# A change to a kernel

A Trainium2 kernel in Tile for eight cores. Each change is traced through the code before it is run; then its result is given, and at the end why.

## The inputs

From the reference program:

~~~python
D_MODEL = 1024
BATCH = 1
SEQ = 256
DEPTH = 2
GRID_W = 64
HEAD_DIM = 64
BRANCH_WIDTH = 512
N_BRANCHES = 4
FOURIER_GROUPS = 8
FOURIER_GROUP_DIM = BRANCH_WIDTH // FOURIER_GROUPS
GQA_Q_HEADS = 8
GQA_KV_HEADS = 2
MLSTM_HEADS = 4
MLSTM_HEAD_DIM = BRANCH_WIDTH // MLSTM_HEADS
MLSTM_CHUNK = 128
DIFF_HEADS = 4
DIFF_QK_DIM = 64
DIFF_V_DIM = 2 * DIFF_QK_DIM
REL_BUCKETS = 32
REL_MAX_DIST = 128
Q_BLOCK = 128
D_FF = 2816
CONV_W = 3
ROPE_BASE = 10000.0
EPS = 1e-6
A_W = BRANCH_WIDTH
B_Q_W = GQA_Q_HEADS * HEAD_DIM
B_KV_W = GQA_KV_HEADS * HEAD_DIM
C_W = BRANCH_WIDTH
C_GATE_W = 4 * MLSTM_HEADS
D_QK_W = DIFF_HEADS * 2 * DIFF_QK_DIM
D_V_W = DIFF_HEADS * DIFF_V_DIM
GATE_W = N_BRANCHES * D_MODEL
SPLIT_WIDTHS = (A_W, B_Q_W, B_KV_W, B_KV_W, C_W, C_W, C_W, C_W, C_GATE_W, D_QK_W, D_QK_W, D_V_W, GATE_W)
IN_WIDTH = A_W + B_Q_W + 2 * B_KV_W + 4 * C_W + C_GATE_W + 2 * D_QK_W + D_V_W + GATE_W
kernel_name = 'hybrid_fourier_gqa_mlstm_diffattn_encoder'
def setup_float32(seed: int = 0) -> dict:
    key = jax.random.key(0)
    ks = jax.random.split(key, 17)
    nrm = lambda k, shape: jax.random.normal(k, shape, F32)
    gate_base = jnp.array([0.0, 3.0, 0.0, 3.0], F32)[None, :, None]
    return {
        'x': nrm(ks[0], (BATCH, SEQ, D_MODEL)),
        'norm_mix_g': 1.0 + 0.02 * nrm(ks[1], (DEPTH, D_MODEL)),
        'w_in': nrm(ks[2], (DEPTH, D_MODEL, IN_WIDTH)) * D_MODEL ** -0.5,
        'mlstm_gate_bias': gate_base + 0.1 * nrm(ks[3], (DEPTH, 4, MLSTM_HEADS)),
        'qk_norm_g': 1.0 + 0.02 * nrm(ks[4], (DEPTH, 2, HEAD_DIM)),
        'mlstm_norm_g': 1.0 + 0.02 * nrm(ks[5], (DEPTH, BRANCH_WIDTH)),
        'diff_lambda': 0.1 * nrm(ks[6], (DEPTH, 4, DIFF_QK_DIM)),
        'diff_norm_g': 1.0 + 0.02 * nrm(ks[7], (DEPTH, DIFF_V_DIM)),
        'rel_bias': 0.5 * nrm(ks[8], (REL_BUCKETS, DIFF_HEADS)),
        'w_branch': nrm(ks[9], (DEPTH, N_BRANCHES, BRANCH_WIDTH, D_MODEL)) * BRANCH_WIDTH ** -0.5,
        'w_out': nrm(ks[10], (DEPTH, D_MODEL, D_MODEL)) * D_MODEL ** -0.5,
        'norm_ffn_g': 1.0 + 0.02 * nrm(ks[11], (DEPTH, D_MODEL)),
        'w_up': nrm(ks[12], (DEPTH, D_MODEL, 2 * D_FF)) * D_MODEL ** -0.5,
        'conv_w': nrm(ks[13], (DEPTH, CONV_W, D_FF)) * CONV_W ** -0.5,
        'conv_b': 0.02 * nrm(ks[14], (DEPTH, D_FF)),
        'w_down': nrm(ks[15], (DEPTH, D_FF, D_MODEL)) * D_FF ** -0.5,
        'final_norm_g': 1.0 + 0.02 * nrm(ks[16], (D_MODEL,)),
    }
def setup_float32(seed=0):
    import zlib
    import numpy as np
    out = dict(_drawn_inputs(seed))
    spreads = {}
    factors = {'qk_norm_g': 8.0,
     'mlstm_norm_g': 6.618,
     'diff_norm_g': 4.496,
     'norm_ffn_g': 2.754,
     'conv_b': 3.888,
     'final_norm_g': 2.871}
    for name, (base, spread) in spreads.items():
        noise = np.random.default_rng([zlib.crc32(name.encode()), seed]).standard_normal(out[name].shape)
        drawn = base * np.exp(spread * noise) if base else spread * noise
        out[name] = __import__('jax').numpy.asarray(drawn.astype(out[name].dtype))
    for name, factor in factors.items():
        out[name] = (out[name] * factor).astype(out[name].dtype)
    return out
def setup_inputs():
    return {k: jnp.asarray(v).astype(jnp.bfloat16) for k, v in setup_float32(0).items()}
~~~

## The kernel

This version passes the check below. Parts that the changes do not touch are left out, as marked.

~~~python
import math
import ml_dtypes
import numpy as np
import concourse.bass as bass
from concourse import mybir
BF = mybir.dt.bfloat16
F32 = mybir.dt.float32
HF = mybir.dt.float16
AF = mybir.ActivationFunctionType
ALU = mybir.AluOpType
AX = mybir.AxisListType
GROUPS = [list(range(8))]
EPS = 1e-6
NB16 = ml_dtypes.bfloat16
LOG=[]
def input_shard_spec():
    eight = ("core_a", "core_b", "hbm")
    return {
        "w_branch": (None, None, None, eight),
        "w_out": (None, None, eight),
        "w_down": (None, eight, None),
        "conv_w": (None, None, eight),
        "conv_b": (None, eight),
    }
def _rel_bucket(rel):
    half, max_exact = 16, 8
    n = np.abs(rel)
    nf = np.maximum(n, 1).astype(np.float32)
    large = max_exact + (
        np.log(nf / np.float32(max_exact)).astype(np.float32)
        / np.float32(math.log(128 / max_exact)) * np.float32(half - max_exact)
    ).astype(np.int32)
    large = np.minimum(large, half - 1)
    return np.where(rel > 0, half, 0) + np.where(n < max_exact, n, large)
ORDER = (
# ... lines 36 to 38 left out
def _tables():
# ... lines 40 to 51 left out
    for c in range(2):
# ... lines 53 to 66 left out
        for u, (off, sc) in enumerate([(c * 128, 0.125), (c * 128, 0.125), (0, 1.0), (128, 1.0)]):
            rope[:, u, 0] = tc_[off:off + 128] * sc
            rope[:, u, 1] = ts_[off:off + 128] * sc
    hot = np.zeros((2, 32, 384), np.float32)
    for c in range(2):
        j = np.arange(384)
        hot[c, _rel_bucket(j - 127 - 128 * c), j] = 1.0
    return dict(eye=np.concatenate([e, e[::-1]], 1).astype(NB16), kb=kb.astype(NB16), kh=kh, hot=hot.astype(NB16))
def kernel(tc, ins, outs):
    nc = tc.nc
    V, S, T, P, D = nc.vector, nc.scalar, nc.tensor, nc.gpsimd, nc.sync
    tabs = {k: nc.inline_tensor(v, name="t_" + k) for k, v in _tables().items()}
    out = outs[0]
    ET = mybir.EngineType
    with (
        tc.sbuf_pool(name="cst", bufs=1) as cp,
        tc.sbuf_pool(name="wts", bufs=1) as wp,
        tc.sbuf_pool(name="act", bufs=1) as ap,
        tc.sbuf_pool(name="tmp", bufs=1) as tp,
        tc.tile_pool(name="dr", bufs=1, space=bass.MemoryType.DRAM) as dp,
        tc.psum_pool(name="psJ", bufs=4) as pj,
        tc.psum_pool(name="psC", bufs=2) as pc,
        tc.psum_pool(name="psD", bufs=1) as pd,
        tc.psum_pool(name="psB", bufs=1) as pb,
    ):
        def cload(shape, dt, name, src, eng):
            t = cp.tile(shape, dt, name=name)
            eng.dma_start(out=t[:], in_=src)
            return t
        X = cp.tile([128, 2, 1024], BF, name="X")
# ... lines 97 to 103 left out
        c = pid % 2
        kb = cload([128, 768], BF, "kb", tabs["kb"][bass.ds(c, 1)].rearrange("o p f -> (o p) f"), S)
        ident, J = eye[:, 0:128], eye[:, 128:256]
        MASK = kb[:, 0:512].rearrange("p (k f) -> p k f", k=2)
        gbias = cload([128, 2, 16], BF, "gbias", ins["mlstm_gate_bias"][:, :, :].rearrange("l a b -> l (a b)").partition_broadcast(128), S)
        kf = cp.tile([128, 512], F32, name="kf")
        identf, TU, TL, ONE = (kf[:, i * 128:(i + 1) * 128] for i in range(4))
        mh = cp.tile([128, 4], F32, name="mh")
        P.memset(mh[:], -0.5)
        ones = cp.tile([128, 1], BF, name="ones")
        P.memset(ones[:], 1.0)
        zt = cp.tile([128, 512], BF, name="zt")
        dm = cp.tile([128, 1], F32, name="dm")
        P.memset(dm[:], 0.0)
        AL = [cp.tile([128, 260], BF, name=f"AL{i}") for i in range(3)]
        for i in range(3):
            P.memset(AL[i][:, 0:2], 0.0)
            P.memset(AL[i][:, 258:260], 0.0)
        hot = cload([32, 384], BF, "hot", tabs["hot"][bass.ds(c, 1)].rearrange("o p f -> (o p) f"), P)
        rb = cload([32, 4], BF, "rb", ins["rel_bias"][:, :], P)
        kh = cload([128, 1408], HF, "kh", tabs["kh"][bass.ds(c, 1)].rearrange("o p f -> (o p) f"), P)
        identh, CD, SD = kh[:, 0:128], kh[:, 128:256], kh[:, 256:384]
        rope = kh[:, 896:1408].rearrange("p (u t d) -> p u t d", u=4, t=2)
        CS = kh[:, 384:896].rearrange("p (k f) -> p k f", k=2)
        prx = cp.tile([20, 128], BF, name="prx")
        P.dma_start(out=prx[16:18], in_=ins["mlstm_norm_g"][:, bass.ds(h * 128, 128)])
        P.dma_start(out=prx[18:20], in_=ins["diff_norm_g"][:, :])
        P.dma_start(out=prx[0:16], in_=ins["norm_ffn_g"][:, :].flatten().rearrange("(r p) -> r p", p=128))
        gb = cload([128, 2, 2, 64], BF, "gb", ins["qk_norm_g"][:, :, :].partition_broadcast(128), P)
        lamt = cload([128, 2, 4, 64], BF, "lamt", ins["diff_lambda"][:, :, :].partition_broadcast(128), P)
        crow = cp.tile([8, 352], BF, name="crow")
        P.dma_start(out=crow[0:6], in_=ins["conv_w"][:, :, :].rearrange("l t f -> (l t) f"))
        P.dma_start(out=crow[6:8], in_=ins["conv_b"][:, :])
        gfin = cload([128, 128], BF, "gfin", ins["final_norm_g"][bass.ds(pid * 128, 128)].partition_broadcast(128), P)
        loads, later = [], []
        def issue(dst, src, depth, gate=()):
            i = D.dma_start(out=dst, in_=src)
            for g in gate:
                tc.add_manual_dep(i.ins, g.ins.name,
                                  mybir.DependencyInfo(mybir.DependencyClass.Sync, mybir.DependencyReason.DATA), reason="pace")
            if depth is not None and len(loads) >= depth:
                tc.add_manual_dep(i.ins, loads[-depth].ins.name,
                                  mybir.DependencyInfo(mybir.DependencyClass.Sync, mybir.DependencyReason.DATA), reason="pace")
            loads.append(i)
        def load(dst, src, depth=None):
            if depth == 0:
                later.append((dst, src))
            else:
                issue(dst, src, depth)
        def pump(n, depth, gate=()):
            for k in range(min(n, len(later))):
                issue(*later.pop(0), depth, gate if k == 0 else ())
        W = [dict() for _ in range(2)]
        def wtile(l, name, shape):
            W[l][name] = wp.tile(shape, BF, name="wu" if name == "wu" else f"{name}{l}")
            return W[l][name]
        def load_cols(dst, l, col, n, depth, split):
            win = ins["w_in"][l].rearrange("(k p) n -> p k n", p=128)
            step = 8 // split
            for k in range(0, 8, step):
                load(dst[:, k:k + step], win[:, k:k + step, bass.ds(col, n)] if not isinstance(col, int) else win[:, k:k + step, col:col + n], depth)
        def load_proj(l, depth, split):
            hh = h * 128
# ... lines 167 to 169 left out
            def one(name, off):
                load_cols(wtile(l, name, [128, 8, 128])[:], l, hh + off, 128, depth, split)
# ... lines 172 to 183 left out
        def load_mix(l, depth, split):
            for n in GORD:
                load_cols(wtile(l, f"G{n}", [128, 8, 128])[:], l, pid * 128 + 4880 + n * 1024, 128, depth, split)
            src = ins["w_branch"][l].rearrange("n (k p) m -> p (n k) m", p=128)
            for n in GORD:
                load(wtile(l, f"M{n}", [128, 4, 128])[:], src[:, n * 4:(n + 1) * 4], depth)
        def load_wo(l, depth):
            wo = wtile(l, "wo", [128, 8, 128])
            src = ins["w_out"][l].rearrange("(k p) m -> p k m", p=128)
            for k in range(0, 8, 4):
                load(wo[:, k:k + 4], src[:, k:k + 4], depth)
        def load_ffn(l, depth):
            wu = wtile(l, "wu", [128, 8, 704])
            src = ins["w_up"][l].rearrange("(k p) n -> p k n", p=128)
            for s in range(2):
                for k in range(0, 8, 4):
                    load(wu[:, k:k + 4, s * 352:(s + 1) * 352], src[:, k:k + 4, bass.ds(pid * 352 + s * 2816, 352)], depth)
            wd = wtile(l, "wd", [128, 3, 1024])
            for i in range(2):
                load(wd[:, i], ins["w_down"][l, i * 128:(i + 1) * 128], depth)
            load(wd[0:96, 2], ins["w_down"][l, 256:352], depth)
        FILL = (6, 2, 3, 3, 2, 4)
        GORD, YORD = (2, 0, 3, 1), (2, 0, 3, 1)
# ... lines 207 to 213 left out
        def rsq(out_, in_, n):
            P.tensor_tensor(out=out_, in0=in_, in1=mh[:, 0:n], op=ALU.pow)
        mxg = cp.tile([128, 16], F32, name="mxg")
        prc = cp.tile([128, 20], F32, name="prc")
        ccv = cp.tile([128, 3, 8], F32, name="ccv")
        gown = cp.tile([128, 4], F32, name="gown")
        ghalf = cp.tile([128, 2], F32, name="ghalf")
        ropeg = [cp.tile([128, 4, 2, 64], F32, name=f"ropeg{l}") for l in range(2)]
        lam = cp.tile([128, 2], F32, name="lam")
        gbf = cp.tile([128, 2, 4], F32, name="gbf")
        hog = cp.tile([128, 2], F32, name="hog")
        dgn = cp.tile([128, 2], F32, name="dgn")
        biasF = cp.tile([128, 256], BF, name="biasF")
        dg = [[[cp.tile([128, 128], BF, name=f"dg{l}{t}{i}") for i in range(3)] for t in range(3)] for l in range(2)]
        lam_init = [0.8 - 0.6 * math.exp(-0.3 * l) for l in range(2)]
        st = {}
        def warm(func):
            j = tp.tile([128, 1], F32, name="warm")
            S.activation(out=j[:], in_=dm[:], func=func)
        def keep_warm(n):
            ps = pd.tile([128, 512], F32, name="d")
            for _ in range(n):
                T.matmul(ps[:], zt[:, 0:128], zt[:], start=True, stop=True)
        cur = {}
        def open_exchange(dsts):
            if "ctx" in cur:
                cur["ctx"].__exit__(None, None, None)
            cur["ctx"] = tc.collective(replica_groups=GROUPS, shared_outs=dsts, sems=len(dsts))
            cur["cc"] = cur["ctx"].__enter__()
            cur["free"] = list(cur["cc"].sems)
        def gather(pairs, **how):
            cc = cur["cc"]
            for pay, dst in pairs:
                sem = cur["free"].pop(0)
                inc = cc.remote_dma_broadcast_einops(dst, pay, remote_sem=sem, **(how or dict(repeat="R p f -> S p R f")))
                cc.wait_inc(sem, inc, acquire=[dst])
        def send_x(pss, c1, g1, base, baseg, dst, sall, xname, nm, fill):
            xn = ap.tile([128, 256], F32, name=xname)
            pays, sqs = [], []
            pq = pc.tile([128, 512], F32, name="c")[:, 0:2]
            for j in range(2):
                sl = slice(j * 128, (j + 1) * 128)
                ps = pss(j)
                pay = tp.tile([128, 128], HF, name=f"pay{j}")
                last = V.scalar_tensor_tensor(out=pay[:], in0=ps, scalar=g1, in1=baseg[:, sl], op0=ALU.mult, op1=ALU.add)
                V.scalar_tensor_tensor(out=xn[:, sl], in0=ps, scalar=c1, in1=base[:, sl], op0=ALU.mult, op1=ALU.add)
                sq = tp.tile([128, 128], BF, name=f"sqs{j}")
# ... lines 261 to 268 left out
                sqs.append(sq)
            keep_warm(fill)
            for j in range(2):
                T.matmul(pq[:, j:j + 1], sqs[j][:], ones[:, 0:1], start=True, stop=True)
            sp = tp.tile([128, 2], F32, name="sp")
            V.tensor_copy(out=sp[:], in_=pq)
            gather([(pays[0][:], dst[:, 0]), (pays[1][:], dst[:, 1]), (sp[:], sall[:])])
            return xn
        def rstd_cols(sall, ssq=None):
            if ssq is None:
                ssq = tp.tile([128, 2], F32, name="ssq")
                V.tensor_reduce(out=ssq[:], in_=sall[:].rearrange("p r j -> p j r"), axis=AX.X, op=ALU.add)
            ms = ap.tile([128, 2], F32, name="ms")
            V.tensor_scalar(out=ms[:], in0=ssq[:], scalar1=1.0 / 1024, scalar2=EPS, op0=ALU.mult, op1=ALU.add)
            rc = ap.tile([128, 2], F32, name="rc")
            rsq(rc[:], ms[:], 2)
            return ms, rc
        def rows_mm(rc):
            ps = pc.tile([128, 512], F32, name="c")[:, 0:256]
            for j in range(2):
                T.matmul(ps[:, j * 128:(j + 1) * 128], rc[:, j:j + 1].to_broadcast([128, 128]), identf, start=True, stop=True)
            return ps
        def normed(po, ps_of, nm, post):
            junk = tp.tile([128, 128], F32, name=nm + "jk")
            so = tp.tile([128, 1], F32, name=nm + "so")
            S.activation(out=junk[:], in_=po, func=AF.Square, accum_out=so[:])
            yield
            s2 = tp.tile([128, 1], F32, name=nm + "s2")
            V.tensor_scalar(out=s2[:], in0=so[:], scalar1=1.0 / 128, scalar2=EPS, op0=ALU.mult, op1=ALU.add)
            ro = tp.tile([128, 1], F32, name=nm + "ro")
            rsq(ro[:], s2[:], 1)
            yield
            ob = tp.tile([128, 128], HF, name=nm + "ob")
# ... lines 302 to 308 left out
        def softmax_exp(pss, nm):
            mx = [tp.tile([128, 1], F32, name=f"{nm}mx{i}") for i in range(2)]
            pr = [tp.tile([128, 256], HF, name=f"{nm}p{i}") for i in range(2)]
            sm = tp.tile([128, 2], F32, name=nm + "sm")
            for i in range(2):
                V.tensor_reduce(out=mx[i][:], in_=pss[i], axis=AX.X, op=ALU.max, negate=True)
                yield
                S.activation(out=pr[i][:], in_=pss[i], func=AF.Exp, bias=mx[i][:], accum_out=sm[:, i:i + 1])
                yield
            return pr, sm
        def feat(ps, wt, q):
            u = st["u"]
            uf = u[:].rearrange("p j k t -> p (j k t)")
            for k in range(8):
                r = uf[:, bass.ds(tcc * 1024 + k * 128, 128)] if q is None else u[:, :, k, :] if q == 2 else u[:, q, k, :]
                T.matmul(ps, wt[:, k, :], r, start=(k == 0), stop=(k == 7))
        def toks(ps, wt, j):
            u = st["u"]
            uf = u[:].rearrange("p j k t -> p (j k t)")
            for k in range(8):
                T.matmul(ps, u[:, j, k, :] if j is not None else uf[:, bass.ds(tcc * 1024 + k * 128, 128)], wt[:, k, :], start=(k == 0), stop=(k == 7))
        def pjt():
            return pj.tile([128, 512], F32, name="j")
        def gen_r(l):
            if l == 1:
                st["rc_ms"] = rstd_cols(st["sall"])
            yield
            ps = rows_mm(st["rc_ms"][1])
            yield
            R = ap.tile([128, 256], F32, name="R")
            S.copy(out=R[:], in_=ps)
            st["R"] = R
            yield
            warm(AF.Exp)
            yield
        def gen_c(l):
            w = W[l]
            psg = pc.tile([128, 512], F32, name="c")[:, 0:32].rearrange("p (j g) -> p j g", j=2)
# ... lines 347 to 350 left out
            gs4 = tp.tile([128, 2, 4], F32, name="gs4")
            for j in range(2):
                V.scalar_tensor_tensor(out=gs4[:, j, :].unsqueeze(2), in0=psg[:, j, :].rearrange("p (g h) -> p g h", h=4)[:, :, bass.ds(vh, 1)],
                                       scalar=rc[:, j:j + 1], in1=gbf[:, l, :].unsqueeze(2), op0=ALU.mult, op1=ALU.add)
            yield
            gi = gs4[:].rearrange("p j (d t) -> p t d j", t=2)
            sp = tp.tile([128, 2, 2], F32, name="spl")
            S.activation(out=sp[:], in_=gi[:, 1], func=AF.Softplus, scale=-1.0)
            yield
            pcu = pc.tile([128, 512], F32, name="c")[:, 0:4].rearrange("p (d j) -> p d j", d=2)
            pcf, spf = pcu.rearrange("p d j -> p (d j)"), sp[:].rearrange("p d j -> p (d j)")
            T.matmul(pcf[:, 0:2], TU, spf[:, 0:2], start=True, stop=False)
            T.matmul(pcf[:, 2:4], TL, spf[:, 2:4], start=False, stop=False)
            T.matmul(pcf[:, 1:3], ONE, spf[:, 0:4:3], start=False, stop=True)
            yield
            ac = tp.tile([128, 2, 2], F32, name="ac")
            V.tensor_tensor(out=ac[:], in0=gi[:, 0], in1=pcu, op=ALU.add)
            bq = tp.tile([128, 2], F32, name="bq")
            V.tensor_copy(out=bq[:].unsqueeze(2), in_=pcu[:, :, bass.ds(vc, 1)])
            yield
            psa = pc.tile([128, 512], F32, name="c")[:].rearrange("p (d s) -> p d s", d=2)
            for d in range(2):
                for j in range(2):
                    T.matmul(psa[:, d, j * 128:(j + 1) * 128], ac[:, d, j:j + 1].to_broadcast([128, 128]), identf, start=True, stop=True)
            yield
            am = tp.tile([128, 2, 256], F32, name="am")
            mx_ = tp.tile([128, 2], F32, name="mx_")
            nm = tp.tile([128, 2], F32, name="nm")
# ... lines 379 to 384 left out
            wgt = [tp.tile([128, 256], F32, name=f"wgt{i}") for i in range(2)]
# ... lines 386 to 389 left out
            fl = tp.tile([128, 2], F32, name="fl")
            V.tensor_tensor(out=fl[:], in0=nm[:], in1=bq[:], op=ALU.add)
            yield
            fle = tp.tile([128, 2], F32, name="fle")
            S.activation(out=fle[:], in_=fl[:], func=AF.Exp)
            yield
            pqk = pc.tile([128, 512], F32, name="c")[:, 0:256]
            T.matmul(pqk, st["QO"][:, 0, :], st["KC"][:], start=True, stop=True)
            yield
            tf = tp.tile([128, 2, 256], BF, name="tf")
            den = tp.tile([128, 2], F32, name="den")
# ... lines 401 to 404 left out
            dn = tp.tile([128, 2], F32, name="dn")
# ... lines 406 to 409 left out
            rd = tp.tile([128, 2], F32, name="rd")
            V.reciprocal(out=rd[:], in_=dn[:])
            yield
            dC = tp.tile([128, 2, 128], BF, name="dC")
# ... lines 414 to 416 left out
            pw = pc.tile([128, 512], F32, name="c")[:, 0:256]
# ... lines 418 to 421 left out
            wT = tp.tile([128, 2, 128], BF, name="cwT")
            V.tensor_copy(out=wT[:].rearrange("p a b -> p (a b)"), in_=pw)
            yield
            po = pc.tile([128, 512], F32, name="c")[:, 0:128]
# ... lines 426 to 428 left out
            yield from normed(po, lambda: pc.tile([128, 1024], HF, name="c")[:, 0:128], "c",
                              lambda pt: st["ylast"].append(V.tensor_tensor(out=st["yo"][2][:], in0=pt, in1=st["OG"][:], op=ALU.mult)))
        def gen_q(l):
# ... lines 432 to 436 left out
            KC = tp.tile([128, 256], HF, name="KC")
# ... lines 438 to 445 left out
            QO = tp.tile([128, 2, 128], HF, name="QO")
            V.tensor_tensor(out=QO[:], in0=psq[:, 0:256].rearrange("p (a b) -> p a b", a=2), in1=st["R"][:, bass.ds(vc * 128, 128)].unsqueeze(1).to_broadcast([128, 2, 128]), op=ALU.mult)
            st["QO"] = QO
            yield
        def gen_v(l):
# ... lines 451 to 456 left out
            VC = tp.tile([128, 2, 128], HF, name="VC")
# ... lines 458 to 461 left out
            so_ = tp.tile([128, 128], F32, name="so_")
            S.activation(out=so_[:], in_=st["QO"][:, 1, :], func=AF.Tanh, scale=0.5)
            yield
            OG = tp.tile([128, 128], F32, name="OG")
# ... lines 466 to 468 left out
        def gen_y():
            gather([(st["yo"][n][:], st["Y"][n][:]) for n in YORD])
            yield
        def gen_d(l):
# ... lines 473 to 479 left out
            R = st["R"]
            KD = tp.tile([128, 256], HF, name="KD")
            V.scalar_tensor_tensor(out=KD[:], in0=psk[:, 0:256], scalar=0.125, in1=R[:], op0=ALU.mult, op1=ALU.mult)
            yield
            QD = tp.tile([128, 128], HF, name="QD")
            V.tensor_tensor(out=QD[:], in0=psk[:, 256:384], in1=R[:, bass.ds(vc * 128, 128)], op=ALU.mult)
            yield
            pss = [pd.tile([128, 512], F32, name="d")[:, 0:256], pjt()[:, 0:256]]
            for m in range(2):
                T.matmul(pss[m], J, biasF[:], start=True, stop=False)
                T.matmul(pss[m], QD[m * 64:(m + 1) * 64, :], KD[m * 64:(m + 1) * 64, :], start=False, stop=True)
            yield
            pr, sm = yield from softmax_exp(pss, "d")
            ri = tp.tile([128, 2], F32, name="dri")
            V.reciprocal(out=ri[:], in_=sm[:])
            yield
            dD = tp.tile([128, 2, 128], HF, name="dD")
# ... lines 497 to 499 left out
            pw = pd.tile([128, 512], F32, name="d")[:, 0:256]
# ... lines 501 to 504 left out
            wT = tp.tile([128, 2, 128], HF, name="dwT")
            S.copy(out=wT[:].rearrange("p a b -> p (a b)"), in_=pw)
            yield
            po = pd.tile([128, 512], F32, name="d")[:, 0:128]
# ... lines 509 to 511 left out
            yield from normed(po, lambda: pd.tile([128, 1024], HF, name="d")[:, 0:128], "d",
                              lambda pt: st["ylast"].append(V.tensor_scalar(out=st["yo"][3][:], in0=pt, scalar1=dgn[:, l:l + 1], scalar2=None, op0=ALU.mult)))
        def gen_e(l):
            psv = pjt()[:, 0:256].rearrange("p (a b) -> p a b", a=2)
            for j in range(2):
                toks(psv[:, j, :], W[l]["Dv"][:], j)
                yield
            rc = st["rc_ms"][1]
            VD = tp.tile([128, 2, 128], HF, name="VD")
            st["VD"] = VD
            for j in range(2):
                S.activation(out=VD[:, j, :], in_=psv[:, j, :], func=AF.Copy, scale=rc[:, j:j + 1])
            yield
        def gen_b(l):
            w = W[l]
            ps = pb.tile([128, 512], F32, name="b")
            qk = ps[:, 0:256].rearrange("p (a b) -> p a b", a=4)
            kv = ps[:, 128:384].rearrange("p (t j b) -> p j t b", t=2, j=2)
            for j in range(2):
                toks(kv[:, j], w["Bkv"][:], j)
                yield
            toks(ps[:, 0:128], w["Bq"][:], None)
            yield
            sq = tp.tile([128, 4, 64], F32, name="sq")
            S.activation(out=sq[:], in_=qk, func=AF.Square)
            yield
            ms, rc = st["rc_ms"]
            em = tp.tile([128, 4], F32, name="em")
            V.tensor_scalar(out=em[:, 0:2], in0=ms[:, bass.ds(vc, 1)].to_broadcast([128, 2]), scalar1=EPS, scalar2=None, op0=ALU.mult)
            V.tensor_scalar(out=em[:, 2:4], in0=ms[:], scalar1=EPS, scalar2=None, op0=ALU.mult)
            yield
            rg = ropeg[l]
            ss = tp.tile([128, 4], F32, name="ss")
            V.tensor_reduce(out=ss[:], in_=sq[:], axis=AX.X, op=ALU.add)
            yield
            s2 = tp.tile([128, 4], F32, name="ss2")
            V.scalar_tensor_tensor(out=s2[:], in0=ss[:], scalar=1.0 / 64, in1=em[:], op0=ALU.mult, op1=ALU.add)
            rs = tp.tile([128, 4], F32, name="rs")
            rsq(rs[:], s2[:], 4)
            yield
            ra = tp.tile([128, 4, 64], F32, name="ra")
            V.tensor_tensor(out=ra[:], in0=qk, in1=rg[:, :, 0, :], op=ALU.mult)
            yield
            rb2 = tp.tile([128, 4, 64], F32, name="rb2")
            V.tensor_tensor(out=rb2[:, :, 0:32], in0=qk[:, :, 32:64], in1=rg[:, :, 1, 0:32], op=ALU.mult)
            V.tensor_tensor(out=rb2[:, :, 32:64], in0=qk[:, :, 0:32], in1=rg[:, :, 1, 32:64], op=ALU.mult)
            yield
            VB = tp.tile([128, 2, 64], HF, name="VB")
            for j in range(2):
                S.activation(out=VB[:, j, :], in_=ps[:, 256 + j * 64:320 + j * 64], func=AF.Copy, scale=rc[:, j:j + 1])
            yield
            V.tensor_tensor(out=ra[:], in0=ra[:], in1=rb2[:], op=ALU.add)
            yield
            qkb = tp.tile([128, 4, 64], HF, name="qkb")
            V.tensor_tensor(out=qkb[:], in0=ra[:], in1=rs[:].unsqueeze(2).to_broadcast([128, 4, 64]), op=ALU.mult)
            yield
            pt = pb.tile([64, 1024], HF, name="b")[:, 0:512].rearrange("p (a b) -> p a b", a=4)
            for i in range(4):
                T.transpose(pt[:, i, :], qkb[:, i, :], identh)
            yield
            qkT = tp.tile([64, 4, 128], HF, name="qkT")
            V.tensor_copy(out=qkT[:], in_=pt)
            yield
            pss = [pb.tile([128, 512], F32, name="b")[:, 0:256], pjt()[:, 0:256]]
            for i in range(2):
                T.matmul(pss[i], qkT[:, i, :], qkT[:, 2:4, :], start=True, stop=True)
            yield
            pr, sm = yield from softmax_exp(pss, "b")
            ri = tp.tile([128, 2], F32, name="bri")
            V.reciprocal(out=ri[:], in_=sm[:])
            yield
            dB = tp.tile([128, 2, 128], HF, name="dB")
            for i in range(2):
                V.tensor_scalar(out=dB[:, i, :], in0=identh, scalar1=ri[:, i:i + 1], scalar2=None, op0=ALU.mult)
            yield
            pw = pb.tile([128, 512], F32, name="b")
            for i in range(2):
                for j in range(2):
                    T.matmul(pw[:, (i * 2 + j) * 128:(i * 2 + j + 1) * 128], pr[i][:, j * 128:(j + 1) * 128], dB[:, i, :], start=True, stop=True)
            yield
            pT = tp.tile([128, 4, 128], HF, name="pT")
            S.copy(out=pT[:].rearrange("p a b -> p (a b)"), in_=pw[:])
            yield
            py = pb.tile([128, 512], F32, name="b")[:, 0:128]
            for i in range(2):
                for j in range(2):
                    T.matmul(py[i * 64:(i + 1) * 64, :], VB[:, j, :], pT[:, i * 2 + j, :], start=(j == 0), stop=(j == 1))
            yield
            st["ylast"].append(S.copy(out=st["yo"][1][:], in_=py))
            yield
        def gen_a(l):
            ps = pjt()[:, 0:256].rearrange("p (a b) -> p a b", a=2)
            for j in range(2):
                toks(ps[:, j, :], W[l]["A"][:], j)
                yield
            rc = st["rc_ms"][1]
            A_ = tp.tile([128, 2, 128], HF, name="A_")
            for j in range(2):
                S.activation(out=A_[:, j, :], in_=ps[:, j, :], func=AF.Copy, scale=rc[:, j:j + 1])
            yield
            ps = pjt()[:, 0:256]
            for j in range(2):
                T.matmul(ps, A_[:, j, :], CS[:, j, :], start=(j == 0), stop=(j == 1))
            yield
            p1 = tp.tile([128, 256], HF, name="p1")
            S.copy(out=p1[:], in_=ps)
            yield
            ps = pjt()[:, 0:128]
            T.matmul(ps, CD, p1[:, 0:128], start=True, stop=False)
            T.matmul(ps, SD, p1[:, 128:256], start=False, stop=True)
            yield
            st["ylast"].append(S.copy(out=st["yo"][0][:], in_=ps))
            yield
        def gen_g(l):
            st["th"] = [ap.tile([128, 256], HF, name=f"th{n}") for n in range(4)]
            for n in GORD:
                ps = pjt()[:, 0:256]
                feat(ps, W[l][f"G{n}"][:], 2)
                yield
                gs = tp.tile([128, 256], F32, name="gs", bufs=2)
                V.tensor_tensor(out=gs[:], in0=ps, in1=st["R"][:], op=ALU.mult)
                yield
                S.activation(out=st["th"][n][:], in_=gs[:], func=AF.Tanh, scale=0.5)
                yield
        def gen_f():
            while True:
                keep_warm(1)
                yield
        def gen_x(l):
            xg = tp.tile([128, 256], F32, name="xg")
            V.tensor_scalar(out=xg[:], in0=st["xr"][:], scalar1=gown[:, 2 + l:3 + l], scalar2=None, op0=ALU.mult)
            st["xg"] = xg
            yield
        def gen_m(l):
            acc = None
            for q, n in enumerate(YORD[:3]):
                ps = pjt()[:, 0:256]
                for k in range(4):
                    T.matmul(ps, W[l][f"M{n}"][:, k, :], st["Y"][n][:, 2 * k:2 * k + 2, :], start=(k == 0), stop=(k == 3))
                yield
                pr_ = tp.tile([128, 256], F32, name="gbp", bufs=2)
                V.scalar_tensor_tensor(out=pr_[:], in0=st["th"][n][:], scalar=1.0, in1=ps, op0=ALU.add, op1=ALU.mult)
                yield
                if acc is None:
                    acc = pr_
                else:
                    nacc = tp.tile([128, 256], F32, name="acc", bufs=2)
                    V.tensor_tensor(out=nacc[:], in0=acc[:], in1=pr_[:], op=ALU.add)
                    acc = nacc
                    yield
            n = YORD[3]
            st["mg"] = [tp.tile([128, 128], HF, name=f"mg{j}") for j in range(2)]
            for j in range(2):
                ps = pjt()[:, 0:128]
                for k in range(4):
                    T.matmul(ps, W[l][f"M{n}"][:, k, :], st["Y"][n][:, 2 * k + j, :], start=(k == 0), stop=(k == 3))
                yield
                pr_ = tp.tile([128, 128], F32, name=f"gbl{j}")
                V.scalar_tensor_tensor(out=pr_[:], in0=st["th"][n][:, j * 128:(j + 1) * 128], scalar=1.0, in1=ps, op0=ALU.add, op1=ALU.mult)
                yield
                V.tensor_tensor(out=st["mg"][j][:], in0=acc[:, j * 128:(j + 1) * 128], in1=pr_[:], op=ALU.add)
                yield
        def run(order, **gens):
            g = dict(gens)
            for k in order:
                n0=len(nc.cur_bb.bb.instructions); next(g[k]); ii=list(nc.cur_bb.bb.instructions); LOG.append((order is ORDER[1],k,[(i.name,str(i.engine),type(i).__name__) for i in ii[n0:]]))
        ctx = tc.manual_schedule(engines={ET.PE, ET.Activation, ET.DVE, ET.SP})
        ctx.__enter__()
        V.memset(zt[:], 0.0)
        keep_warm(13)
        vpid = V.partition_id()
        tpid = T.partition_id()
        vc = vpid % 2
        vh = vpid // 2
        tcc = tpid % 2
        ppt = pc.tile([128, 1024], BF, name="c")[:, 0:16]
        T.transpose(ppt, prm[:], ident[0:16, 0:16])
        V.tensor_copy(out=mxg[:], in_=ppt)
        u = ap.tile([128, 2, 8, 128], HF, name="um")
        ssq0 = tp.tile([128, 2], F32, name="ssq0")
        V.memset(ssq0[:], 0.0)
        for j in range(2):
            jk = tp.tile([128, 1024], BF, name="jkx")
            S.activation(out=jk[:], in_=X[:, j], func=AF.Square, accum_out=ssq0[:, j:j + 1])
        for g in range(4):
            pt = pj.tile([128, 1024], BF, name="j")[:, 0:512].rearrange("p (a b) -> p a b", a=2)
            for k in range(2):
                kk = g * 2 + k
                for j in range(2):
                    T.transpose(pt[:, k, j * 128:(j + 1) * 128], X[:, j, kk * 128:(kk + 1) * 128], ident)
                if g < 3:
                    V.tensor_scalar(out=u[:, :, kk, :], in0=pt[:, k].rearrange("p (j t) -> p j t", j=2), scalar1=mxg[:, kk:kk + 1], scalar2=None, op0=ALU.mult)
                else:
                    S.activation(out=u[:, :, kk, :], in_=pt[:, k].rearrange("p (j t) -> p j t", j=2), func=AF.Copy, scale=mxg[:, kk:kk + 1])
            keep_warm(1)
        hb = pd.tile([128, 512], F32, name="d")[0:4, 0:384]
        T.matmul(hb, rb[:], hot[:], start=True, stop=True)
        st["rc_ms"] = rstd_cols(None, ssq0)
        hbs = tp.tile([4, 384], BF, name="hbs")
        V.tensor_copy(out=hbs[:], in_=hb)
        hbd = dp.tile([4, 384], BF, name="hbd")
        P.dma_start(out=hbd[:], in_=hbs[:])
        P.dma_start(out=biasF[:], in_=bass.AP(tensor=hbd[:].tensor, offset=hbd[bass.ds(h, 1)].offset, ap=[[1, 128], [1, 256]]))
        V.tensor_copy(out=kf[:, 0:128], in_=ident)
        V.tensor_copy(out=kf[:, 128:384], in_=kb[:, 512:768])
        V.memset(ONE, 1.0)
        pt = pc.tile([128, 1024], BF, name="c")[:, 0:256]
        for j in range(2):
            T.transpose(pt[:, j * 128:(j + 1) * 128], X[:, j, bass.ds(tpid * 128, 128)], ident)
        xr = ap.tile([128, 256], F32, name="xr0")
        V.tensor_copy(out=xr[:], in_=pt)
        V.tensor_copy(out=gbf[:].unsqueeze(3), in_=gbias[:].rearrange("p l (g h) -> p l g h", h=4)[:, :, :, bass.ds(vh, 1)])
        warm(AF.Softplus)
        def set_rope(l):
            rg = ropeg[l]
            for u0, gi in ((0, 0), (2, 1)):
                V.tensor_tensor(out=rg[:, u0:u0 + 2, 0, :], in0=rope[:, u0:u0 + 2, 0, :],
                                in1=gb[:, l, gi:gi + 1, :].to_broadcast([128, 2, 64]), op=ALU.mult)
                V.tensor_tensor(out=rg[:, u0:u0 + 2, 1, 0:32], in0=rope[:, u0:u0 + 2, 1, 0:32],
                                in1=gb[:, l, gi:gi + 1, 32:64].to_broadcast([128, 2, 32]), op=ALU.mult)
                V.tensor_tensor(out=rg[:, u0:u0 + 2, 1, 32:64], in0=rope[:, u0:u0 + 2, 1, 32:64],
                                in1=gb[:, l, gi:gi + 1, 0:32].to_broadcast([128, 2, 32]), op=ALU.mult)
        def gen_setup():
            set_rope(0)
            yield
            ppt = pd.tile([128, 1024], BF, name="d")[:, 0:20]
            T.transpose(ppt, prx[:], ident[0:20, 0:20])
            yield
            V.tensor_copy(out=prc[:], in_=ppt)
            V.tensor_scalar(out=hog[:], in0=prc[:, 16:18], scalar1=0.5, scalar2=None, op0=ALU.mult)
            for l in range(2):
                V.tensor_scalar(out=dgn[:, l:l + 1], in0=prc[:, 18 + l:19 + l], scalar1=1.0 - lam_init[l], scalar2=None, op0=ALU.mult)
            yield
            lamp = tp.tile([128, 4, 64], F32, name="lamp")
            lv = lamt[:].rearrange("p l (a b) d -> p (l a) b d", b=2)
            V.tensor_tensor(out=lamp[:], in0=lv[:, :, 0, :], in1=lv[:, :, 1, :], op=ALU.mult)
            lams = tp.tile([128, 4], F32, name="lams")
            V.tensor_reduce(out=lams[:], in_=lamp[:], axis=AX.X, op=ALU.add)
            yield
            lame = tp.tile([128, 4], F32, name="lame")
            S.activation(out=lame[:], in_=lams[:], func=AF.Exp)
            yield
            for l in range(2):
                V.scalar_tensor_tensor(out=lam[:, l:l + 1], in0=lame[:, 2 * l + 1:2 * l + 2], scalar=-lam_init[l],
                                       in1=lame[:, 2 * l:2 * l + 1], op0=ALU.add, op1=ALU.subtract)
            yield
            ppt = pd.tile([128, 1024], BF, name="d")[:, 0:24]
            for i in range(3):
                m = 128 if i < 2 else 96
                T.transpose(ppt[0:m, i * 8:(i + 1) * 8], crow[:, i * 128:i * 128 + m], ident[0:8, 0:8])
                V.tensor_copy(out=ccv[0:m, i, :], in_=ppt[0:m, i * 8:(i + 1) * 8])
            for i in range(2):
                V.tensor_copy(out=gown[:, i:i + 1], in_=mxg[:, bass.ds(vpid + i * 8, 1)])
                V.tensor_copy(out=gown[:, 2 + i:3 + i], in_=prc[:, bass.ds(vpid + i * 8, 1)])
            V.tensor_scalar(out=ghalf[:], in0=gown[:, 2:4], scalar1=0.5, scalar2=None, op0=ALU.mult)
            yield
        def set_diag(l):
            for i in range(3):
                m = 128 if i < 2 else 96
                for t in range(3):
                    V.tensor_scalar(out=dg[l][t][i][0:m, 0:m], in0=ident[0:m, 0:m], scalar1=ccv[0:m, i, l * 3 + t:l * 3 + t + 1], scalar2=None, op0=ALU.mult)
        st["xr"] = xr
        for l in range(2):
            w = W[l]
            L = str(l)
            st["u"] = u
            st["ylast"] = []
            st["Y"] = [ap.tile([128, 8, 128], HF, name=f"Y{n}") for n in range(4)]
            MG = [ap.tile([128, 8, 128], HF, name=f"MG{j}") for j in range(2)]
            v = ap.tile([128, 2, 8, 128], HF, name="vf")
            sall = ap.tile([128, 8, 2], F32, name="sallf")
            open_exchange([st["Y"][n][:] for n in YORD] + [MG[0][:], MG[1][:], v[:, 0], v[:, 1], sall[:]])
            st["yo"] = [ap.tile([128, 128], HF, name=f"yo{n}") for n in range(4)]
            gens = dict(r=gen_r(l), c=gen_c(l), q=gen_q(l), v=gen_v(l), d=gen_d(l), e=gen_e(l), b=gen_b(l), a=gen_a(l),
                        g=gen_g(l), x=gen_x(l), m=gen_m(l), y=gen_y())
            if l == 0:
                gens["s"] = gen_setup()
                gens["f"] = gen_f()
            run(ORDER[l], **gens)
            warm(AF.Gelu_apprx_tanh)
            pump(2, 2, st["ylast"])
            pump(2, 1)
            gather([(st["mg"][j][:], MG[j][:]) for j in range(2)])
            set_diag(l)
            if l == 0:
                set_rope(1)
            keep_warm(FILL[0])
            def wo_mm(j):
                ps = pjt()[:, 0:128]
                for k in range(8):
                    T.matmul(ps, w["wo"][:, k, :], MG[j][:, k, :], start=(k == 0), stop=(k == 7))
                return ps
            xr2 = send_x(wo_mm, 0.5, ghalf[:, l:l + 1], st["xr"][:], st["xg"][:], v, sall, "xr2" + L, "f", FILL[1])
            DR = [ap.tile([128, 8, 128], BF, name=f"DR{j}") for j in range(2)]
            if l == 0:
                un = ap.tile([128, 2, 8, 128], HF, name="um")
                st["sall"] = ap.tile([128, 8, 2], F32, name="sallm")
                open_exchange([DR[0][:], DR[1][:], un[:, 0], un[:, 1], st["sall"][:]])
            else:
                FX = [ap.tile([128, 8, 128], BF, name=f"FX{j}") for j in range(2)]
                sallf = [ap.tile([128, 8, 1], F32, name=f"sallF{j}") for j in range(2)]
                open_exchange([DR[0][:], DR[1][:], FX[0][:], sallf[0][:], FX[1][:], sallf[1][:]])
            wu, wd = w["wu"], w["wd"]
            MM = [128, 128, 96]
            hT = ap.tile([128, 3, 256], BF, name="hT")
            _, rc2 = rstd_cols(sall)
            keep_warm(FILL[2])
            def up(ps, s, i, j):
                for k in range(8):
                    r = v[:, :, k, :] if j == 2 else v[:, j, k, :]
                    T.matmul(ps[0:MM[i]], wu[:, k, s * 352 + i * 128:s * 352 + i * 128 + MM[i]], r, start=(k == 0), stop=(k == 7))
                return ps
            pa_ = [pjt()[:, 0:256] for _ in range(3)]
            for j in range(2):
                for i in range(3):
                    up(pa_[i][:, j * 128:(j + 1) * 128], 0, i, j)
                    if j == 1 and i == 0:
                        psr = rows_mm(rc2)
                        R2 = ap.tile([128, 256], F32, name="R")
                        S.copy(out=R2[:], in_=psr)
            for i in range(3):
                V.tensor_tensor(out=AL[i][0:MM[i], 2:258], in0=pa_[i][0:MM[i]], in1=R2[0:MM[i]], op=ALU.mult)
            if l == 0:
                xg2 = tp.tile([128, 256], F32, name="xg")
                V.tensor_scalar(out=xg2[:], in0=xr2[:], scalar1=gown[:, 1:2], scalar2=None, op0=ALU.mult)
            geR, lin = [], []
            def conv(i):
                m = MM[i]
                pcv = pc.tile([128, 512], F32, name="c")[:, 0:256]
                for t in range(3):
                    T.matmul(pcv[0:m], dg[l][t][i][0:m, 0:m], AL[i][0:m, 1 + t:257 + t], start=(t == 0), stop=(t == 2))
                ge = tp.tile([128, 256], F32, name=f"ge{i}")
                S.activation(out=ge[0:m], in_=pcv[0:m], func=AF.Gelu_apprx_tanh, bias=ccv[0:m, i, 6 + l:7 + l])
                gr = tp.tile([128, 256], F32, name=f"gr{i}")
                V.tensor_tensor(out=gr[0:m], in0=ge[0:m], in1=R2[0:m], op=ALU.mult)
                geR.append(gr)
            def hmul(i):
                V.tensor_tensor(out=hT[0:MM[i], i, :], in0=geR[i][0:MM[i]], in1=lin[i][0:MM[i]], op=ALU.mult)
            lin.append(up(pjt()[:, 0:256], 1, 0, 2))
            conv(0)
            lin.append(up(pjt()[:, 0:256], 1, 1, 2))
            hmul(0)
            conv(1)
            lin.append(up(pjt()[:, 0:256], 1, 2, 2))
            hmul(1)
            conv(2)
            hmul(2)
            if l == 0:
                warm(AF.Softplus)
            DP = [ap.tile([128, 8, 128], BF, name=f"DP{j}") for j in range(2)]
            pds = [[pjt()[:].rearrange("p (a b) -> p a b", a=4) for _ in range(2)] for _ in range(2)]
            def down(j, i):
                for g in range(2):
                    for q in range(4):
                        col = (g * 4 + q) * 128
                        T.matmul(pds[j][g][:, q, :], wd[0:MM[i], i, col:col + 128], hT[0:MM[i], i, j * 128:(j + 1) * 128],
                                 start=(i == 0 and q == 0), stop=(i == 2 and q == 3))
            for j in range(2):
                for i in range(3):
                    down(j, i)
                S.copy(out=DP[j][:, 0:4, :], in_=pds[j][0])
                V.tensor_copy(out=DP[j][:, 4:8, :], in_=pds[j][1])
            gather([(DP[j][:], DR[j][:]) for j in range(2)], rearrange="R p S f -> S p R f")
            keep_warm(FILL[3])
            if l == 0:
                def sum_mm(j):
                    ps = pjt()[:, 0:128]
                    for k in range(8):
                        T.matmul(ps, ident, DR[j][:, k, :], start=(k == 0), stop=(k == 7))
                    return ps
                u = un
                st["xr"] = send_x(sum_mm, 1.0, gown[:, 1:2], xr2[:], xg2[:], u, st["sall"], "xr1", "m", FILL[4])
                keep_warm(FILL[5])
            else:
                ctx.__exit__(None, None, None)
                ctx = tc.manual_schedule(engines={ET.PE, ET.Activation, ET.DVE, ET.SP, ET.Pool})
                ctx.__enter__()
                pairs = []
                for j in range(2):
                    ps = pjt()[:, 0:128]
                    T.matmul(ps, xr2[:, j * 128:(j + 1) * 128], identf, start=True, stop=False)
                    for k in range(8):
                        T.matmul(ps, DR[j][:, k, :], ident, start=False, stop=(k == 7))
                    xo = tp.tile([128, 128], BF, name=f"xo{j}")
                    V.tensor_tensor(out=xo[:], in0=ps, in1=gfin[:], op=ALU.mult)
                    sp = tp.tile([128, 1], F32, name=f"spf{j}")
                    jk = tp.tile([128, 128], F32, name="jkf")
                    S.activation(out=jk[:], in_=ps, func=AF.Square, accum_out=sp[:])
                    pairs += [(xo[:], FX[j][:]), (sp[:], sallf[j][:])]
                gather(pairs)
                for j in range(2):
                    ssq = tp.tile([128, 1], F32, name=f"ssqf{j}")
                    V.tensor_reduce(out=ssq[:], in_=sallf[j][:].rearrange("p r o -> p (r o)"), axis=AX.X, op=ALU.add)
                    ms = tp.tile([128, 1], F32, name=f"msf{j}")
                    V.tensor_scalar(out=ms[:], in0=ssq[:], scalar1=1.0 / 1024, scalar2=EPS, op0=ALU.mult, op1=ALU.add)
                    rf = tp.tile([128, 1], F32, name=f"rf{j}")
                    rsq(rf[:], ms[:], 1)
                    o = tp.tile([128, 1024], BF, name=f"of{j}")
# ... lines 910 to 914 left out
~~~

## The check

Each version is built for the chip and then run in the instruction-level simulator with its race detector on. The run must end, and the outputs must be finite and agree with the reference within bounds. A version can fail by a data race, a semaphore race, a deadlock, NaN or inf, wrong values, a read of memory that it has not written, or a refusal by the build. The simulator fills memory that was never written with NaN and refuses most reads of bytes that still belong to an earlier tile. Tile gives a tile its slot at its first write; tiles of one tag take their slots in the order in which the code first writes them, while other ready work may be reordered; a deadlock over slots is found when the kernel is built.

## Change 1, to the kernel above

~~~diff
--- before.py
+++ after.py
@@ -678,7 +678,9 @@
         ctx = tc.manual_schedule(engines={ET.PE, ET.Activation, ET.DVE, ET.SP})
         ctx.__enter__()
         V.memset(zt[:], 0.0)
-        keep_warm(13)
+        ssq0 = tp.tile([128, 2], F32, name="ssq0")
+        V.memset(ssq0[:], 0.0)
+        keep_warm(11)
         vpid = V.partition_id()
         tpid = T.partition_id()
         vc = vpid % 2
@@ -688,8 +690,6 @@
         T.transpose(ppt, prm[:], ident[0:16, 0:16])
         V.tensor_copy(out=mxg[:], in_=ppt)
         u = ap.tile([128, 2, 8, 128], HF, name="um")
-        ssq0 = tp.tile([128, 2], F32, name="ssq0")
-        V.memset(ssq0[:], 0.0)
         for j in range(2):
             jk = tp.tile([128, 1024], BF, name="jkx")
             S.activation(out=jk[:], in_=X[:, j], func=AF.Square, accum_out=ssq0[:, j:j + 1])
@@ -699,19 +699,14 @@
                 kk = g * 2 + k
                 for j in range(2):
                     T.transpose(pt[:, k, j * 128:(j + 1) * 128], X[:, j, kk * 128:(kk + 1) * 128], ident)
-                if g < 3:
+            for k in range(2):
+                kk = g * 2 + k
+                if kk % 4 != 3:
                     V.tensor_scalar(out=u[:, :, kk, :], in0=pt[:, k].rearrange("p (j t) -> p j t", j=2), scalar1=mxg[:, kk:kk + 1], scalar2=None, op0=ALU.mult)
                 else:
                     S.activation(out=u[:, :, kk, :], in_=pt[:, k].rearrange("p (j t) -> p j t", j=2), func=AF.Copy, scale=mxg[:, kk:kk + 1])
             keep_warm(1)
-        hb = pd.tile([128, 512], F32, name="d")[0:4, 0:384]
-        T.matmul(hb, rb[:], hot[:], start=True, stop=True)
         st["rc_ms"] = rstd_cols(None, ssq0)
-        hbs = tp.tile([4, 384], BF, name="hbs")
-        V.tensor_copy(out=hbs[:], in_=hb)
-        hbd = dp.tile([4, 384], BF, name="hbd")
-        P.dma_start(out=hbd[:], in_=hbs[:])
-        P.dma_start(out=biasF[:], in_=bass.AP(tensor=hbd[:].tensor, offset=hbd[bass.ds(h, 1)].offset, ap=[[1, 128], [1, 256]]))
         V.tensor_copy(out=kf[:, 0:128], in_=ident)
         V.tensor_copy(out=kf[:, 128:384], in_=kb[:, 512:768])
         V.memset(ONE, 1.0)
@@ -738,6 +733,13 @@
             T.transpose(ppt, prx[:], ident[0:20, 0:20])
             yield
             V.tensor_copy(out=prc[:], in_=ppt)
+            hb = pd.tile([128, 512], F32, name="d")[0:4, 0:384]
+            T.matmul(hb, rb[:], hot[:], start=True, stop=True)
+            hbs = tp.tile([4, 384], BF, name="hbs")
+            V.tensor_copy(out=hbs[:], in_=hb)
+            hbd = dp.tile([4, 384], BF, name="hbd")
+            P.dma_start(out=hbd[:], in_=hbs[:])
+            P.dma_start(out=biasF[:], in_=bass.AP(tensor=hbd[:].tensor, offset=hbd[bass.ds(h, 1)].offset, ap=[[1, 128], [1, 256]]))
             V.tensor_scalar(out=hog[:], in0=prc[:, 16:18], scalar1=0.5, scalar2=None, op0=ALU.mult)
             for l in range(2):
                 V.tensor_scalar(out=dgn[:, l:l + 1], in0=prc[:, 18 + l:19 + l], scalar1=1.0 - lam_init[l], scalar2=None, op0=ALU.mult)
~~~

### Trace

1. Hunks in the diff's order.
 - Prologue: `ssq0` and its memset move ahead of the warm-up, and `keep_warm(13)` becomes `keep_warm(11)` (PSUM tag "d", one bank).
 - The old `ssq0` lines go.
 - Transposing loop: the four transposes of a group come first. The copies into `u` are then split by `kk % 4 != 3` between Vector and Scalar (tag "j", `mxg`, `u`).
 - The chain `hb`, `hbs`, `hbd`, `biasF` leaves the prologue.
 - The same chain enters `gen_setup` after the copy to `prc`, with tag "d", two Pool DMAs and the DRAM tile.

2. `ssq0`. The names are defined before use: `ssq0 = tp.tile(...)`, then `V.memset(ssq0[:], 0.0)`. The next accesses are the two Square activations with `accum_out=ssq0[:, j:j + 1]`, and the last is `rstd_cols(None, ssq0)`. Columns 0 and 1 are both zeroed before them. The tag "ssq0" has no second tile, since `rstd_cols` uses "ssq" only when its argument is None. An earlier memset therefore takes no slot from anyone. The Scalar writes still depend on the memset through tile tracking.

3. `keep_warm(11)`. Each matmul has `start=True, stop=True` into one "d" tile whose value nothing reads. `zt` is filled by `V.memset(zt[:], 0.0)` before it. Two fewer matmuls change timing only.

4. Transposing loop, coverage. g=0: kk 0 and 1, both Vector. g=1: kk 2 Vector, kk 3 Scalar. g=2: kk 4 and 5 Vector. g=3: kk 6 Vector, kk 7 Scalar. All eight `u[:, :, kk, :]` are written once. The source `pt[:, k]` is 256 halfwords, seen as `(j t)` = 2 x 128, which matches the destination. The scale operand is `mxg[:, kk:kk + 1]`, F32 [128,1], legal on both engines. `mxg` was written by `V.tensor_copy(out=mxg[:], in_=ppt)` earlier, so Scalar's read gets a cross-engine dependency.

5. Does the split open a PSUM conflict? In g=1 and g=3, Vector reads bytes 0..511 of the bank and Scalar reads bytes 512..1023. Both lie in one "j" tile of 2 KiB, in all four quadrants. The Trainium skill's PSUM page says that two engines reading one bank and quadrant together also raise a collision, so disjoint columns are no excuse. Both accesses are to one tile, however, and Tile's bank-level tracking serializes any same-bank pair of two engines within a tensor. The Scalar read of kk 3 thus waits for the Vector read of kk 2. The same tracking orders both after the PE transposes. Closed by that serialization at bank level, which costs only time.

6. Does moving the copies after all four transposes hurt? For g=1 the PE writes k=0,j=0; k=0,j=1; k=1,j=0; k=1,j=1 in bank slices 0..511 of the 1024 columns. The slices are disjoint, and transposes do not accumulate. Their output is BF from BF `X`, with even runs starting on 4-byte boundaries. The next group uses another of the four "j" slots. Slot reuse by the later `pjt()` waits on both readers. `keep_warm(1)` touches "d" only.

7. `u` is later read by `feat` and `toks` on PE. Its writers are Vector (0,1,2,4,5,6) and Scalar (3,7), all emitted before `run`. Each is a tracked write, so PE waits on both engines.

8. Removal of the prologue chain. The next line there, `rstd_cols(None, ssq0)`, uses none of `hb`, `hbs`, `hbd`. A wait of Vector on the `hb` matmul disappears, but `kf`, `xr` and `gbf` do not depend on it. `kf[:, 0:128]` reads `ident`, which has its own load dependency.

9. Tag "d" in `gen_setup`, with one slot. The second step's `ppt` (20 columns) is written by the transpose, and its last read is `V.tensor_copy(out=prc[:], in_=ppt)`. `hb` is first written by the following `T.matmul(hb, rb[:], hot[:], ...)`. PE waits for that Vector copy, which waits only for the earlier transpose. `hb`'s only read is `V.tensor_copy(out=hbs[:], in_=hb)` in the same step, before any yield, so no other generator can put a "d" tile between them. The later 24-column `ppt` waits for the `hbs` copy, which is already ahead of it. A `gen_f` tile between steps two and three would wait for the `prc` copy, which needs nothing from that matmul. No ring forms.

10. Could `hb` meet `gen_d`'s live `pss[0]`? There the "d" tile spans several yields, from the bias matmul to the Exp. If step three of `s` fell inside that span, PE would wait at `hb` for the Exp. The Exp needs the `m=0` and `m=1` matmuls, already earlier on PE, and a Vector maximum. That maximum could sit behind the `hbs` copy in program order. The interleaving is `ORDER`, which is not printed, so this stays an exposure and not a finding.

11. Who writes `biasF` before its read? The writer is now the Pool DMA in step three of `s`. The reader is `T.matmul(pss[m], J, biasF[:], ...)`, after `gen_d`'s projections and the `KD` and `QD` yields. The unseen `ORDER[0]` decides it. `lam` comes two resumes later in `s`; any lines using it in `gen_d` are left out. An early `s` suits both, and no printed line puts it late. In layer 1 no `s` runs, and `biasF` stays in its own "cst" slot.

12. Operands of the moved chain. `hb` is [4,384] F32 = 1536 bytes, one bank; K is 32 from `rb` and `hot`. The DMA source is `hbs` in SBUF, not PSUM. The DRAM read starts at `hbd[bass.ds(h, 1)].offset` with `[[1,128],[1,256]]` and reaches 127 + 255 = 382 in the row, below 384. `h` is taken from the enclosing scope, and Pool already uses it for `prx`. `hbd` is written by a tracked DMA, and the read names its tensor. The skill's DMA page says same-queue DMAs are not ordered, so the semaphore wait from that tracked dependency is what orders them, with the same expressions as before.

13. The two DMAs now sit inside the open collective context on Pool. Their source waits on Vector's `hbs` copy. The exchange payloads come from `gen_y` and later, after `biasF` has been consumed. Pool's queue may hold `rsq` behind these DMAs, but they wait on PE and Vector work that needs no later Pool result in that step. The first `rsq`, for `rc_ms`, is emitted before them. `gen_b`'s `rsq` would at worst be late. The Trainium skill does not say anything against plain DMAs beside the exchange.

14. Weighing. No printed line gives a certain fault. The riskiest new accesses are the split reads of one PSUM bank, closed by bank-level serialization, and the later write of `biasF`, whose order rests on the unseen `ORDER[0]`. Should that order be wrong, the failure would be an unwritten read or a slot deadlock. The forecast is that the version passes.

Verdict before the run: it passes the check (chance of passing: 80 in 100).

### Result

The version passed the check.

## Why change 1 passed

A near version deadlocked:

~~~text
concourse.bass_interp.DeadlockException: Deadlock detected!
Tile d_426 (needed by I-427, InstMatmult from kernel.py::236) is waiting for a slot of tag 'd' (without tag= or offset=, a tile's tag is its name) of pool 'psD' (bufs=1); all of that tag's slots are held by d_421.
If the tiles on a line above must be live at the same time, raise bufs= for their tag or give some of them another tag.
Core 0, ins I-429, InstMatmult from kernel.py::236 deadlocked waiting for instruction I-427, InstMatmult from kernel.py::236 to start in instruction I-429
[cut]
~~~

From that version to this one:

~~~diff
--- before.py
+++ after.py
@@ -733,4 +733,5 @@
             T.transpose(ppt, prx[:], ident[0:20, 0:20])
             yield
+            V.tensor_copy(out=prc[:], in_=ppt)
             hb = pd.tile([128, 512], F32, name="d")[0:4, 0:384]
             T.matmul(hb, rb[:], hot[:], start=True, stop=True)
@@ -740,5 +741,4 @@
             P.dma_start(out=hbd[:], in_=hbs[:])
             P.dma_start(out=biasF[:], in_=bass.AP(tensor=hbd[:].tensor, offset=hbd[bass.ds(h, 1)].offset, ap=[[1, 128], [1, 256]]))
-            V.tensor_copy(out=prc[:], in_=ppt)
             V.tensor_scalar(out=hog[:], in0=prc[:, 16:18], scalar1=0.5, scalar2=None, op0=ALU.mult)
             for l in range(2):
~~~

The change could most easily have broken at the single slot of tag "d" in `gen_setup`. The transposed `ppt` holds that slot across a `yield`. It is freed only by its last read, `V.tensor_copy(out=prc[:], in_=ppt)`. In this version that copy comes before `hb` is created and before `V.tensor_copy(out=hbs[:], in_=hb)`, so it depends only on the transpose.

The near version put the `prc` copy after the `hbs` copy and both DMAs. Its message says `d_426`, needed by I-427, waits while `d_421` holds the only slot. The blamed matmul line counts out to the one in `keep_warm`. `d_421` is likely `ppt`, and `d_426` likely a `gen_f` tile placed between two resumes of `s`.

The ring would then be: I-427 needs the `prc` copy, which stands on Vector behind the `hbs` copy. That copy needs the `hb` matmul, which stands on PE behind I-427. Even without `gen_f`, `hb` itself would need the slot `ppt` holds.

The rule, from the message and the code: with `bufs=1` and manual order on PE and DVE, the holder's last read must not stand behind work that needs the next tile. The split PSUM reads stay within one tile, where Tile orders different engines by bank. The passing run reported no fault there.

On a chip. No chip run of this version is shown, and a pass in the simulator leaves that open.

The trace in hindsight. The forecast was right. Step 9 decided it: it placed the `prc` copy ahead of `hb` and also tested a `gen_f` tile between steps two and three, which is very likely the near version's ring.

Step 11 is false where it says `lam` "comes two resumes later in `s`". The DMA to `biasF` is in the third resume, the `lamp` and `lams` work in the fourth, `lame` in the fifth and `lam` in the sixth, so it is three later. Step 10 is also too wide where it says that the Exp needs the `m=0` and `m=1` matmuls: the Exp that frees the "d" slot reads `pss[0]`, which only the `m=0` matmuls write.

Steps 10, 11 and 13 leaned on the unprinted `ORDER`, and step 11 also on left-out parts of `gen_d`. The pass settles that this order produces neither a slot ring with `pss[0]` nor an early read of `biasF`; other orders were not run.

To carry over. When a tile is added to a one-slot tag under a manual schedule, check that the previous holder's last read is emitted before any instruction on its engine that waits for the new tile, and before work that other generators interleave can close a ring.
